# A change to a kernel

A Trainium2 kernel in raw Bass. Each change is traced through the code before it is run; then its result is given, and at the end why.

## The inputs

From the reference program:

~~~python
D_MODEL = 1024
BATCH = 1
SEQ = 1024
DEPTH = 1
N_META = 16
CHUNK = 64
GDN_HEADS = 8
GDN_DK = 128
GDN_DV = 128
GDN_CONV = 4
RET_HEADS = 4
RET_DK = 256
RET_DV = 256
D_FF = 2816
FFN_CONV = 3
ROPE_BASE = 10000.0
EPS = 1e-6
GDN_QK = GDN_HEADS * GDN_DK
GDN_V = GDN_HEADS * GDN_DV
RET_QK = RET_HEADS * RET_DK
RET_V = RET_HEADS * RET_DV
IN_WIDTHS = (GDN_QK, GDN_QK, GDN_V, GDN_V, GDN_HEADS, GDN_HEADS,
             RET_QK, RET_QK, RET_V, RET_V, D_MODEL, D_MODEL)
D_IN = sum(IN_WIDTHS)
SPLIT_IDX = tuple(int(i) for i in np.cumsum(IN_WIDTHS)[:-1])
kernel_name = 'hybrid_gdn_retention_convffn_meta'
_drawn_inputs = setup_inputs
def setup_inputs(seed: int = 0) -> dict:
    key = jax.random.key(seed)
    ks = jax.random.split(key, 16)
    f32 = jnp.float32
    nrm = lambda k, shape, s: jax.random.normal(k, shape, f32) * s
    dt = jnp.exp(jax.random.uniform(ks[6], (DEPTH, GDN_HEADS), f32, math.log(1e-3), math.log(1e-1)))
    return {
        'x': nrm(ks[0], (BATCH, SEQ, D_MODEL), 1.0),
        'meta': nrm(ks[1], (N_META, D_MODEL), 1.0),
        'norm1': 1.0 + nrm(ks[2], (DEPTH, D_MODEL), 0.02),
        'w_in': nrm(ks[3], (DEPTH, D_MODEL, D_IN), D_MODEL ** -0.5),
        'gdn_conv_w': nrm(ks[4], (DEPTH, GDN_CONV, 2 * GDN_QK + GDN_V), GDN_CONV ** -0.5),
        'gdn_a_log': jnp.log(jax.random.uniform(ks[5], (DEPTH, GDN_HEADS), f32, 1.0, 16.0)),
        'gdn_dt_bias': dt + jnp.log(-jnp.expm1(-dt)),
        'gdn_norm': 1.0 + nrm(ks[7], (DEPTH, GDN_DV), 0.02),
        'w_out': nrm(ks[8], (DEPTH, D_MODEL, D_MODEL), D_MODEL ** -0.5),
        'norm2': 1.0 + nrm(ks[9], (DEPTH, D_MODEL), 0.02),
        'w_ffn_up': nrm(ks[10], (DEPTH, D_MODEL, 2 * D_FF), D_MODEL ** -0.5),
        'ffn_conv_w': nrm(ks[11], (DEPTH, FFN_CONV, 2 * D_FF), FFN_CONV ** -0.5),
        'ffn_conv_b': nrm(ks[12], (DEPTH, 2 * D_FF), 0.02),
        'w_ffn_down': nrm(ks[13], (DEPTH, D_FF, D_MODEL), D_FF ** -0.5),
        'norm_f': 1.0 + nrm(ks[14], (D_MODEL,), 0.02),
    }
def setup_inputs(seed=0):
    import zlib
    import numpy as np
    out = dict(_drawn_inputs(seed))
    spreads = {}
    factors = {'norm1': 3.116, 'gdn_norm': 8.0, 'norm2': 10.973, 'ffn_conv_b': 22.117, 'norm_f': 23.601}
    for name, (base, spread) in spreads.items():
        noise = np.random.default_rng([zlib.crc32(name.encode()), seed]).standard_normal(out[name].shape)
        drawn = base * np.exp(spread * noise) if base else spread * noise
        out[name] = __import__('jax').numpy.asarray(drawn.astype(out[name].dtype))
    for name, factor in factors.items():
        out[name] = (out[name] * factor).astype(out[name].dtype)
    return out
~~~

## The kernel

This version passes the check below. Parts that the changes do not touch are left out, as marked.

~~~python
import math
from contextlib import ExitStack
import numpy as np
import concourse.bass as bass
from concourse import mybir
F32 = mybir.dt.float32
F32R = mybir.dt.float32r
ACT = mybir.ActivationFunctionType
ALU = mybir.AluOpType
AX = mybir.AxisListType
SB_BASE, SB_BYTES = 16512, 212832
P = 128
D = 1024
KC = D // P
SEQ = 1024
META = 16
CH = 128
NCH = 9
FRONT = 4
T = FRONT + META + SEQ
TW = NCH * CH
PAD = TW - META - SEQ
LEAD = TW - T
N3 = T // 3
GH = 8
RH = 4
HALF = 128
D_FF = 2816
FT = D_FF // P
GCONV = 4
FCONV = 3
EPS = 1e-6
SLOTS = 2
C_COL = FRONT + META - (FCONV - 1)
C_W = T - C_COL
C_N = C_W // 3
# ... lines 37 to 40 left out
T_ROT, T_AB, T_K, T_RV, T_Q, T_V, T_ZB, T_ZA, T_END = 0, 16, 17, 25, 33, 41, 49, 65, 81
T_UP = T_END + KC
T_ALL = T_UP + 2 * FT
IN_STARTS = ([c + P * n for c in (RQ0, RK0) for n in range(8)] + [GA0]
# ... lines 45 to 47 left out
PAR_GCONV = 0
PAR_N1 = PAR_GCONV + GCONV * 24
PAR_N2 = PAR_N1 + KC
PAR_GN = PAR_N2 + KC
PAR_FCONV = PAR_GN + 1
PAR_FB = PAR_FCONV + FCONV * 2 * FT
PAR_NF = PAR_FB + 2 * FT
PAR_W = PAR_NF + KC
PAR_A = PAR_FCONV
C_ID = 0
C_ONES = C_ID + P
C_EPS = C_ONES + P
C_EPSQ = C_EPS + 1
C_HEAD = C_EPSQ + 1
C_TRIU = C_HEAD
C_UPTO = C_TRIU + P
C_BELOW = C_UPTO + P
C_L5 = C_BELOW + P
C_RDEC = C_L5 + 64
C_RROW = C_RDEC + RH * CH
C_RCOL = C_RROW + RH * CH
C_BLK = C_RCOL + RH
C_W_ALL = C_BLK + 4
S_RQ, S_RV, S_K, S_Q, S_V = 0, 16, 24, 32, 40
S_N = 48
BATCH = 4
NBATCH = 3
B32 = 32
INV_STEPS = 2 + 2 * (B32 - 1)
Q_EPS = EPS * P * P
# ... lines 78 to 105 left out
def project_block(pe, psum, bank, wh, wl, xh, xl, k, col, n):
    for part, (w, x) in enumerate(((wh, xh), (wh, xl), (wl, xh))):
        for j in range(3):
            mm = pe.matmul(psum[:, bank + j, 0:n], w[:, k, :], x[:, k, col + n * j:col + n * j + n],
                           start=(k == 0 and part == 0), stop=(k == KC - 1 and part == 2))
    return mm
def project(pe, psum, bank, wh, wl, xh, xl, col, n, block_ready=None):
    for k in range(KC):
        if block_ready is not None:
            pe.wait_ge(block_ready, k + 1)
        mm = project_block(pe, psum, bank, wh, wl, xh, xl, k, col, n)
    return mm
def project_two(pe, psum, wh, wl, xh, xl, col, n, block_ready, done, bank=0, by=1):
    for k in range(KC):
        pe.wait_ge(block_ready, k + 1)
        for s in range(SLOTS):
            mm = project_block(pe, psum, bank + 3 * s, wh[s], wl[s], xh, xl, k, col, n)
            if k == KC - 1:
                mm.then_inc(done, by)
def front_plan():
    plan = []
    add = plan.append
    def unit(t, j):
        if j == 0:
            add(("split", t + 1))
        add(("proj", t, j))
    def weights(t, j):
        if j == 0:
            add(("load", t + 2))
# ... lines 135 to 137 left out
    for t in range(2, T_K):
        for j in range(3):
            unit(t, j)
            weights(t, j)
        if t < T_AB and t % 2:
            add(("rope", t // 2))
    steps = {u: [] for u in range(96)}
# ... lines 145 to 185 left out
    def conv_tile(t):
        return T_K <= t < T_RV or T_Q <= t < T_ZB
    for u in range(96):
        t, j = T_K + u // 3, u % 3
        unit(t, j)
        if j == 1 and conv_tile(t - 1):
            add(("silu", t - 1))
        for step in steps[u]:
# ... lines 194 to 199 left out
    def fill():
# ... lines 201 to 208 left out
        for n in due:
            if n >= 8:
                add(("ysplit", n))
        if j == 2 and t % 2 == 0:
            add(("sig", (t - T_ZB) // 2))
            gates.append((t - T_ZB) // 2)
# ... lines 215 to 270 left out
def stores_before(t):
    return t // 2 if t < T_AB else 8 + (t - T_K) // 2
def convs_before(t):
    return t - T_K if t < T_RV else 8 + max(0, t - T_Q)
def program(nc, io, sc, out):
    with ExitStack() as ctx:
        end, place = [SB_BASE], {}
        def sb(name, shape, dt=F32, over=None):
            n = 4 * math.prod(shape[1:])
            if over is None:
                place[name] = end[0]
                end[0] += -(-n // 32) * 32
            return nc.alloc_sbuf_tensor_at(name, shape, dt, offset=place[name] if over is None else over)
        def sem(name):
            return ctx.enter_context(nc.semaphore("f1_" + name))
        psum = ctx.enter_context(nc.psum_tensor("a_psum", [P, 8, 512], F32))
        arena = ctx.enter_context(nc.sbuf_tensor("arena", [P, SB_BYTES // 4], F32))
# ... lines 288 to 312 left out
        al = [sb(f"act_lo{s}", [P, SEQ], F32R, over=place["y"] + 8 * SEQ * s + 4 * SEQ) for s in range(4)]
        dh = [sb(f"down_hi{s}", [P, D], F32R, over=free + 4 * D * s) for s in range(SLOTS)]
        dl = [sb(f"down_lo{s}", [P, D], F32R, over=free + 4 * D * (2 + s)) for s in range(SLOTS)]
        draw = [sb(f"down_raw{s}", [P, D], over=free + 4 * D * (4 + s)) for s in range(SLOTS)]
        raw, acc, st = post[0:2], post[2], post[3:5]
        spare = post[5:7]
        LOG_G, BETA, NBEG, EGL, KDEC, MB, NK = (slice(n * GH, n * GH + GH) for n in range(7))
        def tile8(flat):
            return flat.rearrange("p (h c) -> p h c", c=P)
        def yrow(n):
            return tile8(y[:, n, 0:1024])
        def erow(at, n=1024):
            return tile8(ext[:, at:at + n])
        def brow(n):
            return tile8(post[n][:, 0:1024])
        def wr(t):
            return erow(4096 + 1024 * (t - 1)) if t in (1, 2) else w_raw[:, :, :]
        def w_seen(t):
            return w_in[t if t < 3 else 0], 16 * max(1, t - 1 if t != 2 else 1)
# ... lines 332 to 363 left out
            "r_ld", "p_rqd", "pe_rsc", "d_rsc", "pe_rtk", "pe_rtv", "d_rkd", "a_rv", "pe_ro", "a_rosq", "a_rosh",
            "d_rosl"))
        pe_rss, a_roln, a_roro, d_ron, ob_st, pe_rst, d_rS = (sem(n) for n in (
            "pe_rss", "a_roln", "a_roro", "d_ron", "ob_st", "pe_rst", "d_rS"))
        p_prep, a_dn, pe_kk, d_nk, d_m, a_nk, a_comp, d_tin, p_inv, d_tout, x_st = (sem(n) for n in (
            "p_prep", "a_dn", "pe_kk", "d_nk", "d_m", "a_nk", "a_comp", "d_tin", "p_inv", "d_tout", "x_st"))
        mk_ld, mg_ld, m_st, xc_ld, q_ld, k_ld = ([sem(f"{n}{s}") for s in range(2)] for n in (
            "mk_ld", "mg_ld", "m_st", "xc_ld", "q_ld", "k_ld"))
        v_ld, g_ld, m_ld, p_exp, p_q2, d_z = (sem(n) for n in ("v_ld", "g_ld", "m_ld", "p_exp", "p_q2", "d_z"))
        d_dec, a_dec, a_eg, p_qd, pe_qk, d_attn, pe_q5, d_q5, pe_r5, d_x5, pe_t6, a_x6, pe_q6, a_q6, pe_r6, d_x6 = (
            sem(n) for n in ("d_dec", "a_dec", "a_eg", "p_qd", "pe_qk", "d_attn", "pe_q5", "d_q5", "pe_r5", "d_x5",
                             "pe_t6", "a_x6", "pe_q6", "a_q6", "pe_r6", "d_x6"))
        pe_tv, d_vb, pe_tk, d_kd, pe_kS, d_R, pe_T, a_v, pe_o, a_osq, a_osh, d_osl, pe_su, d_S, pe_oss, a_oln = (
            sem(n) for n in ("pe_tv", "d_vb", "pe_tk", "d_kd", "pe_kS", "d_R", "pe_T", "a_v", "pe_o", "a_osq", "a_osh",
                             "d_osl", "pe_su", "d_S", "pe_oss", "a_oln"))
        a_oro, d_on, oa_st = (sem(n) for n in ("a_oro", "d_on", "oa_st"))
        a_sig, d_gate, o_ld, yb_ld, yb_st = (sem(n) for n in ("a_sig", "d_gate", "o_ld", "yb_ld", "yb_st"))
        h_in, y_high, y_split, h_added, squared, summed, ss_ready, rms2, x2_hi, x2_split = (sem(n) for n in (
            "h_in", "y_high", "y_split", "h_added", "squared", "summed", "ss_ready", "rms2", "x2_hi", "x2_split"))
        f_evac, conv, silu, prod, act_hi, act_lo, d_in, d_hi, d_lo, down, added = (sem(n) for n in (
            "f_evac", "conv", "silu", "prod", "act_hi", "act_lo", "d_in", "d_hi", "d_lo", "down", "added"))
        o_sqd, o_sum, o_ss, o_rms, o_scaled, out_d, out_p, out_st = (sem(n) for n in (
            "o_sqd", "o_sum", "o_ss", "o_rms", "o_scaled", "out_d", "out_p", "out_st"))
        block = ctx.enter_context(nc.Block())
        plan = front_plan()
        def const(at, n):
            return cst[:, at:at + n]
        ident, ones = const(C_ID, P), const(C_ONES, P)
        eps, epsq = const(C_EPS, 1), const(C_EPSQ, 1)
        def third(buf, j):
            return buf[:, N3 * j:N3 * j + N3]
        def heads(g):
            return slice(4 * g, 4 * g + 4)
        def four(bank):
            return psum[:, bank, :].rearrange("p (h c) -> p h c", c=P)
        def two_banks(bank):
            return psum[:, bank:bank + 2, :].rearrange("p b c -> p (b c)")
        def odd32(x, g):
            return x[:, heads(g), :].rearrange("p h (n t b) -> p (h n) t b", t=2, b=B32)[:, :, 1, :]
        def seen(c):
            return slice(CH - B32, CH) if c == 0 else slice(0, CH)
        def row(tab):
            return tab.rearrange("p (o c) -> p o c", o=1)
        def col(tab):
            return tab.rearrange("p (h o) -> p h o", o=1)
        def weights_of(t):
            return io["w_in"][t] if t < T_END else io["w_out"][t - T_END] if t < T_UP else io["w_up"][t - T_UP]
        sq, ssq, rbc = (post[0][:, 0:C_W], post[1][:, 0:C_W]), post[3][:, 0:C_W], post[4][:, 0:C_W]
        f_raw, f_acc = [x[:, 0:C_W] for x in post[0:2]], [x[:, 0:SEQ] for x in post[2:4]]
        o_sqb, o_sum2, o_sq7, o_rms2 = ([x[:, 512 * n:512 * n + 512] for n in range(2)] for x in post[0:4])
        def out_bank(m):
            return 2 + 3 * (m % 2)
        def down_part(i, part):
            return [(16 * i + 8 * part + g, (0, 1, 2, 6, 7, 0, 6, 7)[g], g, part) for g in range(8)]
        def half_of(m, half):
            return res[:, m, 2 + 512 * half:2 + 512 * half + 512]
        def banks3(bank):
            return psum[:, bank:bank + 3, 0:C_N]
        def thirds(x):
            return x.rearrange("p (b c) -> p b c", b=3)
        def tiles_done(t):
            return 3 * t + 3
        DVE_OUT = (0, 1, 2, 4, 6)
        POOL_OUT = (3, 5, 7)
        def gate_base(n):
            return 3 * n if n <= 8 else 24 + 4 * (n - 8)
        @block.sync
        def _(sp):
            mix = sc["mix"].rearrange("s p c -> p s c")
            oa, ob = (sc[n].rearrange("s p c -> p s c") for n in ("oa", "ob"))
            def store(t, slot, done, count):
                sp.wait_ge(done, count)
                sp.dma_start(sc["mix"][slot, :, LEAD:TW], st[t % 2][:, :]).then_inc(stored[t % 2], 16)
            def stored_up_to(t):
                for n in range(2):
                    sp.wait_ge(stored[n], 16 * (8 + sum(1 for m in range(T_K, t + 1) if m % 2 == n)))
            for step in plan:
                kind, a = step[0], step[1:]
                if kind == "intro":
                    sp.dma_start(cst[:, :], io["cst"]).then_inc(consts_in, 16)
                    for k in range(KC):
                        sp.dma_start(y[:, k, :], io["xT"][:, k, :]).then_inc(x_in[(k + 2) // 2 if k > 1 else k], 16)
                        if k == 1:
                            sp.dma_start(par[:, :], io["par"][:, 0:PAR_A]).then_inc(params_in, 16)
                    for t in range(3):
                        sp.dma_start(wr(t), io["w_in"][t]).then_inc(w_in[t], 16)
                    sp.dma_start(rope, io["rope"]).then_inc(rope_in, 16)
                    sp.dma_start(arow[:, 0, :], io["gdn_a_log"].broadcast_to((P, GH))).then_inc(params_in, 16)
                    sp.dma_start(arow[:, 1, :], io["gdn_dt_bias"].broadcast_to((P, GH))).then_inc(params_in, 16)
                    sp.wait_ge(zero_set, 1)
                    sp.dma_start(mix[:, :, 0:LEAD],
                                 row(zero[:, 0:LEAD]).broadcast_to((P, S_N, LEAD))).then_inc(zero_done, 16)
                elif kind == "load":
                    t = a[0]
                    sp.wait_ge(w_lo, t if t > 3 else 1)
                    sp.dma_start(wr(t), weights_of(t)).then_inc(w_in[0], 16)
                elif kind == "rope":
                    i = a[0]
                    store(0, S_RQ + 2 * i, d_rope, 6 * i + 4)
                    store(1, S_RQ + 2 * i + 1, d_rope, 6 * i + 6)
                elif kind == "rvstore":
                    t = a[0]
                    store(t, S_RV + t - T_RV, evac, 3 * t + 3)
                elif kind == "ab" and a[0] == 2:
                    sp.wait_ge(rows_out, 1)
                    sp.dma_start(sc["grow"], grows[:, :]).then_inc(grow_stored, 16)
                elif kind == "silu":
# ... lines 471 to 583 left out
            def load(t):
                sp.wait_ge(w_lo, t)
                sp.dma_start(w_raw[:, :, :], weights_of(t)).then_inc(w_in[0], 16)
            for t in range(T_END + 2, T_UP + 2):
                load(t)
            for j in range(FT):
                for t in (T_UP + 2 + 2 * j, T_UP + 3 + 2 * j):
                    if t < T_ALL:
# ... lines 592 to 608 left out
        def _(pe):
            def turn(src, bank):
                for h in range(8):
                    mm = pe.transpose(psum[:, bank + h // 4, (h % 4) * P:(h % 4) * P + P], src[:, h, :], ident)
                return mm
            for step in plan:
                kind, a = step[0], step[1:]
                if kind == "proj":
# ... lines 617 to 623 left out
                    for k in range(KC):
                        for part, (w, x) in enumerate(((wh[t % 2], xh), (wh[t % 2], xl), (wl[t % 2], xh))):
                            mm = pe.matmul(psum[:, u % 2, 0:n], w[:, k, :], x[:, k, at0 + n * j:at0 + n * j + n],
                                           start=(k == 0 and part == 0), stop=(k == KC - 1 and part == 2))
                    mm.then_inc(units_done, 1)
                elif kind == "intro":
# ... lines 630 to 852 left out
            def w_out_part(m, ks):
                s = (T_END + m) % 2
                for k in ks:
                    pe.wait_ge(y_split, k + 1)
                    mm = project_block(pe, psum, out_bank(m), wh[s], wl[s], y_hi, y_lo, k, 0, C_N)
                if ks[-1] == KC - 1:
                    mm.then_inc(units_done, 3)
            pe.wait_ge(d_on, NCH)
            pe.wait_ge(w_lo, T_END + 1)
            w_out_part(0, range(0, 7))
            pe.wait_ge(w_lo, T_END + 2)
            w_out_part(1, range(0, 5))
            w_out_part(0, range(7, 8))
            w_out_part(1, range(5, 8))
            for m in range(2, KC):
                pe.wait_ge(w_lo, T_END + m + 1)
                pe.wait_ge(h_added, m - 1)
                w_out_part(m, range(KC))
            def up(j, s, ks):
                t = T_UP + 2 * j + s
                for k in ks:
                    pe.wait_ge(x2_split, k + 1)
                    mm = project_block(pe, psum, 3 * s, wh[t % 2], wl[t % 2], xh, xl, k, 0, C_N)
                if ks[-1] == KC - 1:
                    mm.then_inc(units_done, 3)
            pe.wait_ge(w_lo, T_UP + 1)
            pe.wait_ge(h_added, KC - 1)
            pe.wait_ge(evac, 3 * T_END)
            up(0, 0, range(0, 7))
            pe.wait_ge(h_added, KC)
            pe.wait_ge(summed, KC - 1)
            for b in range(3):
                mm = pe.matmul(psum[:, 5 + b, 0:C_N], ones, ssq[:, b * C_N:(b + 1) * C_N], start=True, stop=True)
            mm.then_inc(ss_ready, 1)
            up(0, 0, range(7, 8))
            pe.wait_ge(w_lo, T_UP + 2)
            pe.wait_ge(rms2, 1)
            up(0, 1, range(KC))
            def down_products(i, part, after=None):
                last = i == FT // 2 - 1
                hi = (wh[1], wh[0]) if last else dh
                lo = (wl[1], wl[0]) if last else dl
                hi, lo = ([x.rearrange("p k c -> p (k c)") if last else x for x in w] for w in (hi, lo))
                base = 16 * i + 8 * part
                pe.wait_ge(act_lo, 2 * i + 2)
                pe.wait_ge(d_lo, 2 * i + 2)
                for n, bank, m, half in down_part(i, part):
                    pe.wait_ge(added, base + (0, 0, 0, 0, 0, 1, 4, 5)[n - base])
                    x = slice(512 * half, 512 * half + 512)
                    for s in range(2):
                        a = (2 * i + s) % 4
                        for k, (w, v) in enumerate(((hi[s], ah[a]), (hi[s], al[a]), (lo[s], ah[a]))):
                            mm = pe.matmul(psum[:, bank, :], w[:, m * P:m * P + P], v[:, x], start=(s == 0 and k == 0),
                                           stop=(s == 1 and k == 2))
                    mm.then_inc(down, 1)
                    if after is not None and m == 2:
                        after()
            for j in range(1, FT):
                pe.wait_ge(w_lo, T_UP + 2 * j + 1)
                pe.wait_ge(f_evac, 2 * j - 1)
                if j > 2:
                    pe.wait_ge(added, 8 * (j - 3) + 6)
                up(j, 0, range(KC))
                pe.wait_ge(w_lo, T_UP + 2 * j + 2)
                pe.wait_ge(f_evac, 2 * j)
                up(j, 1, range(KC))
                if j > 1:
                    pe.wait_ge(f_evac, 2 * j + 1)
                    down_products((j - 2) // 2, j % 2)
            pe.wait_ge(f_evac, 2 * FT)
            def sums(half):
                pe.wait_ge(o_sum, 6 * half + 6)
                pe.wait_ge(o_sqd, 8 * half + 8)
                pe.matmul(psum[:, 3 + half, :], ones, o_sum2[half], start=True, stop=False)
                pe.matmul(psum[:, 3 + half, :], ones, o_sq7[half], start=False, stop=True).then_inc(o_ss, 1)
            down_products(FT // 2 - 1, 0)
            down_products(FT // 2 - 1, 1, lambda: sums(0))
            sums(1)
        @block.scalar
        def _(act):
            loaded = [None]
            def table(name):
                if loaded[0] != name:
                    act.preload_act_table_set(name)
                    loaded[0] = name
            LNEXP, SILU, SIGMOID = "natural_log_exp_and_others", "silu_and_others", "sigmoid_and_others"
            def split_high(t):
                act.wait_ge(*w_seen(t))
                if t >= 2:
                    act.wait_ge(units_done, 3 * (t - 2) + 3)
                act.activation(wh[t % 2][:, :, :], wr(t), ACT.Copy).then_inc(w_hi, 1)
            def y_highs(n):
                act.wait_ge(d_gate, gate_base(n) + 4)
                if n == 8:
                    act.wait_ge(d_on, NCH)
                act.activation(y_hi[:, n - 8, :], acc[:, 0:C_W], ACT.Copy).then_inc(y_high, 1)
            for step in plan:
                kind, a = step[0], step[1:]
                if kind == "intro":
                    table(LNEXP)
                    for k in range(KC):
                        act.wait_ge(x_in[(k + 2) // 2 if k > 1 else k], 32 if k > 1 else 16)
                        if k >= 4:
                            act.wait_ge(pe_xss, k - 3)
                        act.activation(post[k % 4][:, :], y[:, k, :], ACT.Square).then_inc(a_xsq, 1)
                    act.activation(ones_r[:, :], ones, ACT.Copy)
                    split_high(0)
                    split_high(1)
                    act.wait_ge(pe_xss, KC)
                    act.activation(post[4][:, :].rearrange("p (b c) -> p b c", b=3), psum[:, 2:5, 0:N3], ACT.Ln,
                                   bias=eps, scale=1.0 / D).then_inc(rms_ready, 1)
                    act.wait_ge(rms_ready, 1)
                    act.activation(post[4][:, :], post[4][:, :], ACT.Exp, scale=-0.5).then_inc(rms_ready, 1)
                    for k in range(KC):
                        act.wait_ge(normed, k + 1)
                        act.activation(xh[:, k, :], y[:, k, :], ACT.Copy).then_inc(x_hi, 1)
                    split_high(2)
                    for s in range(2):
                        act.wait_ge(units_done, 3 * s + 3)
                        act.activation(raw[s][:, :].rearrange("p (b c) -> p b c", b=3),
# ... lines 973 to 1108 left out
                    for g in range(2):
                        act.wait_ge(pe_o, 2 * c + g + 1)
                        act.activation(o_ro[:, heads(g), :], four(2 + g), ACT.Square).then_inc(a_osq, 1)
                    act.wait_ge(d_z, c + 1)
                    act.wait_ge(pe_oss, c)
                    act.activation(o_hi[:, :, :], o_sq[c % 2], ACT.Copy).then_inc(a_osh, 1)
                elif kind == "oss":
                    c = a[0]
                    table(LNEXP)
                    act.wait_ge(pe_oss, c + 1)
                    act.wait_ge(d_z, c + 1)
                    act.activation(o_ro.rearrange("p h c -> p (h c)"), two_banks(6), ACT.Ln, bias=epsq,
                                   scale=1.0 / P).then_inc(a_oln, 1)
                    act.wait_ge(a_oln, c + 1)
                    act.activation(o_ro, o_ro, ACT.Exp, scale=-0.5).then_inc(a_oro, 1)
                elif kind == "sig":
                    n = a[0]
                    table(SIGMOID)
                    act.wait_ge(evac, 3 * (T_ZB + 2 * n) + 6)
                    act.wait_ge(yb_st, 16 * min(n, 8))
                    if n:
                        act.wait_ge(d_gate, gate_base(n))
                    if n > 8:
                        act.wait_ge(y_split, n - 8)
                    act.activation(acc[:, 0:C_W], raw[0][:, 0:C_W], ACT.Sigmoid).then_inc(a_sig, 1)
                    act.activation(raw[1][:, 0:C_W], raw[1][:, 0:C_W], ACT.Sigmoid).then_inc(a_sig, 1)
                elif kind == "ysplit":
                    y_highs(a[0])
            split_high(T_END + 1)
            y_highs(15)
            table(LNEXP)
            for m in range(KC):
                split_high(T_END + 2 + m)
                act.wait_ge(h_added, m + 1)
                act.activation(xh[:, m, 0:C_W], res[:, m, :], ACT.Copy, scale=par[:, PAR_N2 + m:PAR_N2 + m + 1]
                               ).then_inc(x2_hi, 1)
                if m == 0:
                    act.wait_ge(y_split, KC)
                if m >= 3:
                    act.wait_ge(summed, m - 2)
                act.activation(sq[m % 2] if m else ssq, res[:, m, :], ACT.Square).then_inc(squared, 1)
            act.wait_ge(ss_ready, 1)
            act.activation(thirds(rbc), banks3(5), ACT.Ln, bias=eps, scale=1.0 / D).then_inc(rms2, 1)
            act.wait_ge(rms2, 1)
            act.activation(rbc, rbc, ACT.Exp, scale=-0.5).then_inc(rms2, 1)
            table(SILU)
            def down_high(j, into):
                act.wait_ge(d_in, 16 * (2 * (j // 2) + 2))
                act.activation(into, draw[j % 2][:, :], ACT.Copy).then_inc(d_hi, 1)
            for j in range(FT):
                t = T_UP + 2 * j
                if t + 2 < T_ALL:
                    split_high(t + 2)
                if j >= 2 and j % 2 == 0:
                    act.wait_ge(down, 8 * (j - 2))
                    for s in range(2):
                        down_high(j - 2 + s, dh[s][:, :])
                if j == FT - 1:
                    act.wait_ge(units_done, tiles_done(t))
                    down_high(FT - 2, wh[t % 2].rearrange("p k c -> p (k c)"))
                act.wait_ge(conv, 6 * j + 3)
                act.activation(f_acc[0], f_acc[0], ACT.Silu).then_inc(silu, 1)
                if t + 3 < T_ALL:
                    split_high(t + 3)
                if j == FT - 1:
                    act.wait_ge(units_done, tiles_done(t + 1))
                    down_high(FT - 1, wh[(t + 1) % 2].rearrange("p k c -> p (k c)"))
                act.wait_ge(prod, j + 1)
                if j >= 4:
                    act.wait_ge(down, 16 * ((j - 4) // 2 + 1))
                act.activation(ah[j % 4][:, :], f_acc[0], ACT.Copy).then_inc(act_hi, 1)
            table(LNEXP)
            def square(m, half):
                act.wait_ge(added, 8 * FT + 8 * (half - 2) + m + 1)
                into = o_sum2[half] if m == 0 else o_sq7[half] if m == KC - 1 else o_sqb[m % 2]
                if m == 0 and half == 0:
                    act.wait_ge(act_lo, FT)
                if 0 < m < KC - 1:
                    if m >= 3 or half:
                        act.wait_ge(o_sum, 6 * half + max(m - 2, 0))
                act.activation(into, half_of(m, half), ACT.Square).then_inc(o_sqd, 1)
                if m in POOL_OUT:
                    act.wait_ge(o_sqd, 8 * half + m + 1)
                    act.activation(half_of(m, half), half_of(m, half), ACT.Copy,
                                   scale=par2[:, PAR_NF - PAR_FCONV + m:PAR_NF - PAR_FCONV + m + 1]).then_inc(o_scaled, 1)
            def roots(half):
                act.wait_ge(o_ss, half + 1)
                act.activation(o_rms2[half], psum[:, 3 + half, :], ACT.Ln, bias=eps, scale=1.0 / D).then_inc(o_rms, 1)
                act.wait_ge(o_rms, 2 * half + 1)
                act.activation(o_rms2[half], o_rms2[half], ACT.Exp, scale=-0.5).then_inc(o_rms, 1)
            for m in range(KC):
                square(m, 0)
            for m in range(KC):
                square(m, 1)
                if m == 2:
                    roots(0)
            roots(1)
        @block.vector
        def _(dve):
            def split_low(t):
                dve.wait_ge(w_hi, t + 1)
                dve.tensor_tensor(wl[t % 2][:, :, :], wr(t), wh[t % 2][:, :, :].bitcast(F32),
                                  ALU.subtract).then_inc(w_lo, 1)
            def y_lows(n):
                dve.wait_ge(y_high, n - 7)
                dve.tensor_tensor(y_lo[:, n - 8, :], acc[:, 0:C_W], y_hi[:, n - 8, :].bitcast(F32),
                                  ALU.subtract).then_inc(y_split, 1)
            for step in plan:
                kind, a = step[0], step[1:]
                if kind == "intro":
                    split_low(0)
                    split_low(1)
                    dve.wait_ge(rms_ready, 2)
                    dve.wait_ge(params_in, 16)
                    def low_part(k):
                        dve.wait_ge(normed, k + 1)
                        dve.wait_ge(x_hi, k + 1)
                        dve.tensor_tensor(xl[:, k, :], y[:, k, :], xh[:, k, :].bitcast(F32),
                                          ALU.subtract).then_inc(x_split, 1)
                    for k in range(KC):
                        dve.scalar_tensor_tensor(out=y[:, k, :], in0=y[:, k, :], scalar=par[:, PAR_N1 + k:PAR_N1 + k + 1],
                                                 in1=post[4][:, :], op0=ALU.mult, op1=ALU.mult).then_inc(normed, 1)
                        if k:
                            low_part(k - 1)
                    low_part(KC - 1)
# ... lines 1234 to 1256 left out
                elif kind == "conv":
# ... lines 1258 to 1262 left out
                    dve.wait_ge(a_silu, q)
                    def tap(j):
                        return raw[t % 2][:, 1 + j:1 + j + n], par[:, 24 * j + tile:24 * j + tile + 1]
                    x, w = tap(0)
                    dve.tensor_scalar(acc[:, 0:n], x, w, None, ALU.mult).then_inc(d_conv, 1)
                    for j in range(1, GCONV):
                        x, w = tap(j)
                        dve.wait_ge(d_conv, 4 * q + j)
                        dve.scalar_tensor_tensor(out=acc[:, 0:n], in0=x, scalar=w, in1=acc[:, 0:n], op0=ALU.mult,
# ... lines 1272 to 1300 left out
                elif kind == "r_sc":
# ... lines 1302 to 1304 left out
                    dve.tensor_tensor(rsc[:, :, seen(c)], four(7)[:, :, seen(c)],
                                      const(C_RDEC, RH * CH).rearrange("p (h c) -> p h c", h=RH)[:, :, seen(c)],
                                      ALU.mult).then_inc(d_rsc, 1)
                elif kind == "r_trk" and a[0] + 1 < NCH:
                    c = a[0]
                    dve.wait_ge(pe_rtk, c + 1)
# ... lines 1311 to 1502 left out
                    dve.wait_ge(h_in, 32)
                dve.tensor_tensor(thirds(res[:, m, :]), banks3(out_bank(m)), thirds(res[:, m, :]), ALU.add).then_inc(h_added, 1)
                split_low(T_END + 2 + m)
                dve.wait_ge(x2_hi, m + 1)
                dve.scalar_tensor_tensor(out=xl[:, m, 0:C_W], in0=res[:, m, :], scalar=par[:, PAR_N2 + m:PAR_N2 + m + 1],
                                         in1=xh[:, m, 0:C_W].bitcast(F32), op0=ALU.mult, op1=ALU.subtract
                                         ).then_inc(x2_split, 1)
            dve.wait_ge(rms2, 2)
            def evacuate(j, s):
                dve.wait_ge(units_done, tiles_done(T_UP + 2 * j + s))
                if j:
                    dve.wait_ge(conv, 6 * (j - 1) + 3 * s + 3)
                dve.tensor_tensor(thirds(f_raw[s]), banks3(3 * s), thirds(rbc), ALU.mult).then_inc(f_evac, 1)
            def tap(j, s, k):
                def weight(at):
                    at += j + FT * s - PAR_FCONV
                    return par2[:, at:at + 1]
                if k == 0:
                    dve.wait_ge(f_evac, 2 * j + s + 1)
                    if j:
                        dve.wait_ge(act_lo, j)
                    dve.tensor_scalar(f_acc[s], f_raw[s][:, 0:SEQ], weight(PAR_FCONV), weight(PAR_FB), ALU.mult,
                                      ALU.add).then_inc(conv, 1)
                else:
                    dve.wait_ge(conv, 6 * j + 3 * s + k)
                    dve.scalar_tensor_tensor(out=f_acc[s], in0=f_raw[s][:, k:k + SEQ], scalar=weight(PAR_FCONV + 2 * FT * k),
                                             in1=f_acc[s], op0=ALU.mult, op1=ALU.add).then_inc(conv, 1)
            def add_down(i, part, g):
                n, bank, m, half = down_part(i, part)[g]
                dve.wait_ge(down, n + 1)
                if i:
                    dve.wait_ge(added, n - 15)
                dve.tensor_tensor(half_of(m, half), psum[:, bank, :], half_of(m, half), ALU.add).then_inc(added, 1)
            def split_down(j, of, into):
                dve.wait_ge(d_hi, j + 1)
                dve.tensor_tensor(into, draw[j % 2][:, :], of.bitcast(F32), ALU.subtract).then_inc(d_lo, 1)
            def gate_product(j):
                dve.wait_ge(silu, j + 1)
                dve.wait_ge(conv, 6 * j + 6)
                dve.tensor_tensor(f_acc[0], f_acc[0], f_acc[1], ALU.mult).then_inc(prod, 1)
            def split_act(j):
                dve.wait_ge(act_hi, j + 1)
                dve.tensor_tensor(al[j % 4][:, :], f_acc[0], ah[j % 4][:, :].bitcast(F32), ALU.subtract).then_inc(act_lo, 1)
            for j in range(FT):
                t, last = T_UP + 2 * j, j == FT - 1
                i, part = (j - 2) // 2, j % 2
                def adds(*gs):
                    if j >= 2:
                        for g in gs:
                            add_down(i, part, g)
                evacuate(j, 0)
                for k in range(FCONV):
                    tap(j, 0, k)
                if t + 2 < T_ALL:
                    split_low(t + 2)
                if j >= 2 and j % 2 == 0:
                    for s in range(2):
                        split_down(j - 2 + s, dh[s][:, :], dl[s][:, :])
                if last:
                    split_down(j - 1, *(x[t % 2].rearrange("p k c -> p (k c)") for x in (wh, wl)))
                evacuate(j, 1)
                tap(j, 1, 0)
                adds(0)
                tap(j, 1, 1)
                adds(1)
                tap(j, 1, 2)
                if last:
                    gate_product(j)
                    adds(2)
                    split_act(j)
                    split_down(j, *(x[(t + 1) % 2].rearrange("p k c -> p (k c)") for x in (wh, wl)))
                    adds(3, 4, 5, 6, 7)
                else:
                    adds(2, 3, 4)
                    gate_product(j)
                    adds(5)
                    if t + 3 < T_ALL:
                        split_low(t + 3)
                    adds(6)
                    split_act(j)
                    adds(7)
            def finish(half):
                dve.wait_ge(o_rms, 2 * half + 2)
                for m in DVE_OUT:
                    dve.wait_ge(o_sqd, 8 * half + m + 1)
                    dve.scalar_tensor_tensor(out=half_of(m, half), in0=half_of(m, half),
                                             scalar=par2[:, PAR_NF - PAR_FCONV + m:PAR_NF - PAR_FCONV + m + 1],
                                             in1=o_rms2[half], op0=ALU.mult, op1=ALU.mult).then_inc(out_d, 1)
            for part in range(2):
                for g in range(8):
                    add_down(FT // 2 - 1, part, g)
                    if part and g == 6:
                        finish(0)
            finish(1)
        @block.gpsimd
        def _(pool):
            pool.memset(zero, 0.0).then_inc(zero_set, 1)
            for step in plan:
                kind, a = step[0], step[1:]
                if kind == "m_load":
                    c = a[0]
                    if c == 0:
                        pool.wait_ge(d_rope, 48)
                        pool.wait_ge(ab_step, 13)
                    if c >= 2:
                        pool.wait_ge(m_st[c % 2], 16 * ((c - 1) // 2))
                        pool.wait_ge(a_comp, 4 * (c - 1))
                    pool.wait_ge(mg_ld[c % 2], 16 * (c // 2 + 1))
                    pool.tensor_tensor(md[c % 2], mg[c % 2], col(gcum[:, c * GH:c * GH + GH]).broadcast_to((P, GH, CH)),
                                       ALU.subtract).then_inc(p_prep, 1)
                    pool.wait_ge(p_prep, 2 * c + 1)
                    pool.tensor_tensor(md[c % 2], md[c % 2], row(const(C_BELOW, P)).broadcast_to((P, GH, CH)),
                                       ALU.add).then_inc(p_prep, 1)
                elif kind == "r_sc" and a[0]:
                    c = a[0]
                    pool.wait_ge(r_ld, 16 * (c + 1))
                    pool.wait_ge(pe_ro, c)
                    pool.tensor_tensor(rqd.rearrange("p (h a) c -> p h a c", a=2),
                                       r_in[:, 0:8, :].rearrange("p (h a) c -> p h a c", a=2),
                                       const(C_RROW, RH * CH).rearrange("p (h o c) -> p h o c", h=RH, o=1).broadcast_to(
                                           (P, RH, 2, CH)), ALU.mult).then_inc(p_rqd, 1)
                elif kind == "r_sc":
                    pool.sem_inc(p_rqd, 1)
                elif kind == "inv":
                    b, j0, j1 = a
                    if j0 == 0:
                        pool.wait_ge(d_tout, 2 * b)
                        pool.memset(xb, 0.0).then_inc(p_inv, 1)
                        pool.wait_ge(p_inv, INV_STEPS * b + 1)
                        pool.memset(xb[:, 0:B32 * B32:B32 + 1], 1.0).then_inc(p_inv, 1)
                        pool.wait_ge(d_tin, b + 1)
                    for j in range(j0, j1):
                        rows_, cols_ = B32 - 1 - j, j + 1
                        prod = xtmp[:, 0:rows_ * cols_].rearrange("p (r s) -> p r s", s=cols_)
# ... lines 1637 to 1680 left out
            def pool_finish(half):
                pool.wait_ge(o_rms, 2 * half + 2)
                for n, m in enumerate(POOL_OUT):
                    pool.wait_ge(o_scaled, 3 * half + n + 1)
                    pool.tensor_tensor(half_of(m, half), half_of(m, half), o_rms2[half], ALU.mult).then_inc(out_p, 1)
            for half in range(2):
                for m in range(1, KC - 1):
# ... lines 1688 to 1690 left out
                    pool.tensor_tensor(o_sum2[half], o_sum2[half], o_sqb[m % 2], ALU.add).then_inc(o_sum, 1)
                    if half and m == 5:
                        pool_finish(0)
            pool_finish(1)
INPUTS = ("x", "meta", "norm1", "w_in", "gdn_conv_w", "gdn_a_log", "gdn_dt_bias", "gdn_norm", "w_out", "norm2",
          "w_ffn_up", "ffn_conv_w", "ffn_conv_b", "w_ffn_down", "norm_f")
def layer(nc, io, out):
    sc = {
        "mix": nc.dram_tensor("mix_scratch", (S_N, P, TW), F32, kind="Internal").ap(),
        "oa": nc.dram_tensor("oa_scratch", (GH, P, TW), F32, kind="Internal").ap(),
        "ob": nc.dram_tensor("ob_scratch", (GH, P, TW), F32, kind="Internal").ap(),
        "yb": nc.dram_tensor("yb_scratch", (GH, P, C_W), F32, kind="Internal").ap(),
        "grow": nc.dram_tensor("grow_scratch", (NCH * GH, P), F32, kind="Internal").ap(),
        "m": nc.dram_tensor("m_scratch", (NCH, P, GH, P), F32, kind="Internal").ap(),
        "x": nc.dram_tensor("x_scratch", (NBATCH, P, 1024), F32, kind="Internal").ap(),
        "xt": nc.dram_tensor("xt_scratch", (NBATCH, P, 1024), F32, kind="Internal").ap(),
    }
    program(nc, io, sc, out)
def layouts(inputs):
    def tiles(w, starts, narrow=None):
        blocks = w.reshape(KC, P, -1)
        out = np.zeros((len(starts), P, KC, P), np.float32)
        for n, at in enumerate(starts):
            cut = blocks[:, :, at:at + (2 * GH if at == narrow else P)].transpose(1, 0, 2)
            out[n, :, :, 0:cut.shape[2]] = cut
        return out
# ... lines 1717 to 1720 left out
    par = np.concatenate([a["gdn_conv_w"][0].reshape(GCONV * 24, P).T, a["norm1"][0].reshape(KC, P).T,
                          a["norm2"][0].reshape(KC, P).T, a["gdn_norm"][0].reshape(1, P).T,
                          a["ffn_conv_w"][0].reshape(FCONV * 2 * FT, P).T, a["ffn_conv_b"][0].reshape(2 * FT, P).T,
                          a["norm_f"].reshape(KC, P).T], 1)
    up = [x for j in range(FT) for x in (j * P, D_FF + j * P)]
    return {
        "xT": xT,
# ... lines 1728 to 1734 left out
def kernel(**inputs):
# ... lines 1736 to 1741 left out
    io = {n[3:]: nc.dram_tensor(n, a.shape, mybir.dt.from_np(a.dtype), kind="ExternalInput").ap()
          for n, a in arrays.items()}
    out = nc.dram_tensor("out_0", (D, SEQ), F32, kind="ExternalOutput").ap()
# ... lines 1745 to 1748 left out
~~~

## The check

Each version is built for the chip and then run in the instruction-level simulator with its race detector on. The run must end, and the outputs must be finite and agree with the reference within bounds. A version can fail by a data race, a semaphore race, a deadlock, NaN or inf, wrong values, a read of memory that it has not written, or a refusal by the build. The simulator fills memory that was never written with NaN and refuses most reads of bytes that still belong to an earlier tile.

## Change 1, to the kernel above

~~~diff
--- before.py
+++ after.py
@@ -414,7 +414,8 @@
         def out_bank(m):
             return 2 + 3 * (m % 2)
         def down_part(i, part):
-            return [(16 * i + 8 * part + g, (0, 1, 2, 6, 7, 0, 6, 7)[g], g, part) for g in range(8)]
+            first = 0 if 2 * i + part >= FT - 3 else 3
+            return [(16 * i + 8 * part + g, (first, first + 1, first + 2, 6, 7, first, 6, 7)[g], g, part) for g in range(8)]
         def half_of(m, half):
             return res[:, m, 2 + 512 * half:2 + 512 * half + 512]
         def banks3(bank):
@@ -910,13 +911,14 @@
             for j in range(1, FT):
                 pe.wait_ge(w_lo, T_UP + 2 * j + 1)
                 pe.wait_ge(f_evac, 2 * j - 1)
-                if j > 2:
-                    pe.wait_ge(added, 8 * (j - 3) + 6)
                 up(j, 0, range(KC))
+                pe.wait_ge(f_evac, 2 * j)
+                if 1 < j < FT - 1:
+                    down_products((j - 2) // 2, j % 2)
+                    pe.wait_ge(added, 8 * (j - 2) + 6)
                 pe.wait_ge(w_lo, T_UP + 2 * j + 2)
-                pe.wait_ge(f_evac, 2 * j)
                 up(j, 1, range(KC))
-                if j > 1:
+                if j == FT - 1:
                     pe.wait_ge(f_evac, 2 * j + 1)
                     down_products((j - 2) // 2, j % 2)
             pe.wait_ge(f_evac, 2 * FT)
@@ -1159,10 +1161,6 @@
                 t = T_UP + 2 * j
                 if t + 2 < T_ALL:
                     split_high(t + 2)
-                if j >= 2 and j % 2 == 0:
-                    act.wait_ge(down, 8 * (j - 2))
-                    for s in range(2):
-                        down_high(j - 2 + s, dh[s][:, :])
                 if j == FT - 1:
                     act.wait_ge(units_done, tiles_done(t))
                     down_high(FT - 2, wh[t % 2].rearrange("p k c -> p (k c)"))
@@ -1177,6 +1175,10 @@
                 if j >= 4:
                     act.wait_ge(down, 16 * ((j - 4) // 2 + 1))
                 act.activation(ah[j % 4][:, :], f_acc[0], ACT.Copy).then_inc(act_hi, 1)
+                if j % 2 and j < FT - 1:
+                    act.wait_ge(down, 8 * (j - 1))
+                    for s in range(2):
+                        down_high(j - 1 + s, dh[s][:, :])
             table(LNEXP)
             def square(m, half):
                 act.wait_ge(added, 8 * FT + 8 * (half - 2) + m + 1)
@@ -1553,34 +1555,32 @@
                 evacuate(j, 0)
                 for k in range(FCONV):
                     tap(j, 0, k)
+                    if not last:
+                        adds(*((0,), (1,), (2, 3))[k])
                 if t + 2 < T_ALL:
                     split_low(t + 2)
-                if j >= 2 and j % 2 == 0:
-                    for s in range(2):
-                        split_down(j - 2 + s, dh[s][:, :], dl[s][:, :])
+                if not last:
+                    adds(4, 5, 6, 7)
                 if last:
                     split_down(j - 1, *(x[t % 2].rearrange("p k c -> p (k c)") for x in (wh, wl)))
                 evacuate(j, 1)
-                tap(j, 1, 0)
-                adds(0)
-                tap(j, 1, 1)
-                adds(1)
-                tap(j, 1, 2)
+                for k in range(FCONV):
+                    tap(j, 1, k)
+                    if last and k < 2:
+                        adds(k)
+                gate_product(j)
                 if last:
-                    gate_product(j)
                     adds(2)
                     split_act(j)
                     split_down(j, *(x[(t + 1) % 2].rearrange("p k c -> p (k c)") for x in (wh, wl)))
                     adds(3, 4, 5, 6, 7)
                 else:
-                    adds(2, 3, 4)
-                    gate_product(j)
-                    adds(5)
                     if t + 3 < T_ALL:
                         split_low(t + 3)
-                    adds(6)
                     split_act(j)
-                    adds(7)
+                    if j % 2:
+                        for s in range(2):
+                            split_down(j - 1 + s, dh[s][:, :], dl[s][:, :])
             def finish(half):
                 dve.wait_ge(o_rms, 2 * half + 2)
                 for m in DVE_OUT:
~~~

### Trace

1. The hunks in order.
- `down_part`: the first-bank trio becomes `first`, which is 3 when 2i+part < 19 and 0 from 19 on. Banks 6 and 7 stay.
- PE loop: the `added` wait before `up(j, 0)` is dropped. `down_products` for 1<j<21 moves between `up(j,0)` and `up(j,1)`, followed by a wait `added >= 8(j-2)+6`. j=21 keeps the old place.
- ACT: the even-j `down_high` pair at the loop head is removed.
- ACT: an odd-j pair (j<21) is added after the `ah` copy, with `down >= 8(j-1)`. It touches `dh`, `draw` and `d_hi`.
- DVE: all adds move before `evacuate(j,1)` for j<21. `gate_product` moves directly behind the taps, and `split_down` moves to the end of odd j.

2. Bank map. `up(j,0)` writes banks 0-2 and `up(j,1)` writes 3-5. With q=2i+part, the loop runs q=j-2 for j=2..21. So q=0..18 uses (3,4,5,6,7,3,6,7), and q=19,20,21 uses (0,1,2,6,7,0,6,7). `add_down` reads its bank from the same `down_part`, so writer and reader agree.

3. Does `up(j,0)` still need an `added` wait? Banks 0-2 are written only by `up(.,0)` until q=19. The earlier reader is `evacuate(j-1,0)`, which brings f_evac to 2j-1. That is the wait left in front, checked at j=1 (1), j=10 (19) and j=21 (41). The removed wait guarded banks that the down products no longer use. Closed.

4. Down products in banks 3-5.
- At j=2 PE waits `f_evac >= 4`, which is evacuate(1,1), the last reader of banks 3-5.
- Groups g=0..4 also wait `added >= 8(j-2)`, all adds of the previous part.
- g=5 reuses bank 3 after base+1 (add 0). g=6 reuses bank 6 after base+4 (add 3), and g=7 reuses bank 7 after base+5 (add 4).
- Banks 6 and 7 at j=2 were last read by the ACT Ln over banks 5-7. PE waited `rms2 >= 1` for it before `up(0,1)`. Closed.

5. `up(j,1)` follows in banks 3-5. Their last readers are adds g=0,1,2 and g=5. The wait `added >= 8(j-2)+6` covers the first six adds: 6 at j=2, 70 at j=10, 150 at j=20. Different banks keep PE and DVE apart while g=6 and g=7 are read. The Trainium skill's PSUM page makes the bank the safe unit, and `first_mm` clears only its own bank. No two groups are open at once in one bank here.

6. The tail. At j=21 `up(21,0)` waits f_evac 41 and `up(21,1)` waits f_evac 42. Banks 3-5 were freed of q=18 by the wait of 150 at j=20. Then f_evac 43 frees banks 0-2 before q=19 writes them, and `added >= 152` holds after DVE iteration 20. Parts q=20,21 start at added 160 and 168. `sums` writes banks 3 and 4 after f_evac 44 and after adds through q=18. No overlap.

7. Is there a cycle between PE and DVE at a middle j=10?
- PE: up(10,0), f_evac 20 (DVE iteration 9), q=8 needing act_lo 10 and d_lo 10.
- DVE iteration 9 ends with `split_act(9)` and `split_down(8), split_down(9)`, giving act_lo 10 and d_lo 10.
- DVE 10: evacuate(10,0), tap, add 0 (down 65), tap, add 1, tap, adds 2 and 3, `split_low(t+2)`, adds 4-7. PE g=5 needs add 0, g=6 needs add 3, g=7 needs add 4. Each add comes ahead of the group that needs it and waits only on earlier groups.
- `split_low(t+2)` needs ACT's `split_high(t+2)`, which needs only up(10,0) and the load.
For odd j=11, q=9 needs act_lo 10 and d_lo 10, already met. At j=2 the counts needed are 2 and 2, produced at the end of DVE iteration 1. No cycle.

8. ACT order at odd j=9: split_high(t+2), silu (conv 57), split_high(t+3) (up(9,1) done), prod 10, `down >= 48`, ah copy, then `down >= 64` and the pair 8,9. PE's q=7 ends at down 64 before up(9,1), so this wait is already satisfied. DVE's `split_low(t+3)` relies on a split_high placed before the prod wait, and `gate_product` comes before that split_low. Consistent.

9. Overwriting `dh` and `dl`. At odd j the old contents are tiles j-3 and j-2, read by q=j-3 and q=j-2. The total of down after them is 8(j-1), exactly the wait: 0 at j=1, 16 at j=3, 144 at j=19. DVE writes `dl` after `d_hi >= j`, which ACT increments after that same wait. At j=20 no pair runs; q=18 and q=19 both read tiles 18 and 19, untouched until then. The last tiles 20 and 21 go to `wh`/`wl`, guarded by `units_done`. Counts: d_hi and d_lo reach 20 at j=19 and 22 at j=21.

10. Are the `draw` rows loaded one iteration earlier in time? ACT at odd j waits d_in 16(j+1), rows 0..j. The SP loop at its own j first issues load(T_UP+2+2j) and load(T_UP+3+2j). The second waits `w_lo >= T_UP+3+2j`, satisfied by DVE's `split_low(t+2)` of iteration j, before the point of need. The row load itself is in lines left out. If row j follows these loads and reuses its slot after split_down(j-2), then d_lo j-1 is needed: for j=3 that is 2, reached at the end of iteration 1. The changed schedule makes d_lo no later than before. Nothing printed blocks it.

11. Could `dh` at j=1 hit memory still in use? Its address `free` is in left-out lines. ACT has by then waited for up(1,1), hence for every earlier PE read in order, and for prod 2 from DVE. Formerly the write came just after up(2,0). No printed reader lies between those points.

12. `ah`/`al`: at j=4 ACT waits down 16 (q=1, issued at PE j=3). At j=21 it waits 144. Both are before the iteration's own needs. `f_acc[0]` is rewritten only after act_lo j, and `gate_product` still waits conv 6j+6 and silu j+1. Each same-engine reader thus has its semaphore.

13. DVE in the last iteration: adds(0) and adds(1) follow taps 0 and 1 as before, then tap 2, gate_product, adds(2), split_act, split_down, adds(3..7). PE's q=19 runs after f_evac 43, before DVE add 0 waits on it. Its g=6 needs add 3, which comes after split_down(21); that needs ACT's down_high(21), which depends only on up(21,1), conv and d_in. No cycle.

14. Weighing. Arithmetic and accumulation order are unchanged, operands are of the same kinds, and no buffer grew. The riskiest new access is the down products in banks 3-5 between evacuate(j-1,1) and `up(j,1)`. It is closed by `pe.wait_ge(f_evac, 2 * j)` before and `pe.wait_ge(added, 8 * (j - 2) + 6)` after. The remaining doubt is the unseen `draw` loading order, where a cycle would be a hang. The forecast is that the version passes.

Verdict before the run: it passes the check (chance of passing: 89 in 100).

### Result

The version passed the check. It also gave the right result on a Trainium2 chip.

## Why change 1 passed

A near version deadlocked:

~~~text
DeadlockException: Deadlock detected!
simulate(): machine quiescent with 19 timeline(s) still parked — deadlock:
  core 0 I-10099: parked on SemWait { wait: SyncWait { sync_type: semaphore, id: 238, ant_name: Some("f1_d_lo"), wait_mode: sem_ge_imm, wait_value: Some(2), wait_reg: None }, receive_overhead_ns: 12 }
  core 0 I-16236: parked on SemWait { wait: SyncWait { sync_type: semaphore, id: 231, ant_name: Some("f1_conv"), wait_mode: sem_ge_imm, wait_value: Some(15), wait_reg: None }, receive_overhead_ns: 8 }
[cut]
~~~

From that version to this one:

~~~diff
--- before.py
+++ after.py
@@ -1162,8 +1162,4 @@
                 if t + 2 < T_ALL:
                     split_high(t + 2)
-                if j >= 2 and j % 2 == 0:
-                    act.wait_ge(down, 8 * (j - 2))
-                    for s in range(2):
-                        down_high(j - 2 + s, dh[s][:, :])
                 if j == FT - 1:
                     act.wait_ge(units_done, tiles_done(t))
@@ -1180,4 +1176,8 @@
                     act.wait_ge(down, 16 * ((j - 4) // 2 + 1))
                 act.activation(ah[j % 4][:, :], f_acc[0], ACT.Copy).then_inc(act_hi, 1)
+                if j % 2 and j < FT - 1:
+                    act.wait_ge(down, 8 * (j - 1))
+                    for s in range(2):
+                        down_high(j - 1 + s, dh[s][:, :])
             table(LNEXP)
             def square(m, half):
@@ -1562,7 +1562,4 @@
                 if not last:
                     adds(4, 5, 6, 7)
-                if j >= 2 and j % 2 == 0:
-                    for s in range(2):
-                        split_down(j - 2 + s, dh[s][:, :], dl[s][:, :])
                 if last:
                     split_down(j - 1, *(x[t % 2].rearrange("p k c -> p (k c)") for x in (wh, wl)))
@@ -1582,4 +1579,7 @@
                         split_low(t + 3)
                     split_act(j)
+                    if j % 2:
+                        for s in range(2):
+                            split_down(j - 1 + s, dh[s][:, :], dl[s][:, :])
             def finish(half):
                 dve.wait_ge(o_rms, 2 * half + 2)
~~~

The place most likely to break is the ring between the down products and the adds. PE now runs `down_products` before `up(j, 1)` and begins with `pe.wait_ge(d_lo, 2 * i + 2)`. DVE now runs `adds(...)` between the taps of slot 0, each waiting on `down`. So `d_lo` must be complete before those adds.

In this version it is. At odd j, `split_down(j - 1 + s, dh[s][:, :], dl[s][:, :])` follows `split_act(j)`, so j=1 leaves `d_lo` at 2 before j=2 adds anything. ACT supplies `d_hi` in the same odd iteration, where its wait is `down >= 8 * (j - 1)`, 0 at j=1.

The near version kept both splits in even j, and on DVE behind all eight adds. At j=2, DVE's `add_down` 0 waits `down >= 1`, PE waits `d_lo >= 2`, and the two `split_down` calls stand behind that add. The message shows a wait on `f1_d_lo` for 2 and one on `f1_conv` for 15. The second is likely ACT's `conv >= 6 * j + 3` at j=2, since DVE stopped after its first tap, at 13. The rule comes from the code: an in-order stream cannot reach an increment behind a wait that needs it.

Banks 3-5 are kept by `f_evac >= 2 * j` before the products and `added >= 8 * (j - 2) + 6` after them.

The trace in hindsight. The forecast was right. Step 7 decided it: it puts `split_down(8), split_down(9)` at the end of DVE iteration 9, and "The counts needed are 2 and 2, produced at the end of DVE iteration 1" for j=2, which is the count the near version never reached. Steps 4 and 5 close the bank reuse; the recount gives 70 at j=10 and 150 at j=20. Step 9 closes `dh` and `dl`, with 0, 16 and 144. 

Step 10 rested on left-out lines for the `draw` loads, and step 11 on the unprinted `free`. The pass settles the feared hang from the load order and shows no overlap fault in the simulator.

To carry over. When consumers such as `adds` move earlier in an in-order engine's stream, check that the same stream has already issued every increment (here `d_lo`) that their producer on the other engine waits for, starting with the first trip that uses it.
